# A change to a kernel

A Trainium2 kernel in Tile. Each change is traced through the code before it is run; then its result is given, and at the end why.

## The inputs

From the reference program:

~~~python
D_MODEL = 1024
BATCH = 1
SEQ = 256
DEPTH = 2
N_HEADS = 8
N_KV_HEADS = 2
HEAD_DIM = 64
ATTN_WIDTH = N_HEADS * HEAD_DIM
KV_WIDTH = N_KV_HEADS * HEAD_DIM
WINDOW = 128
ROT_DIM = HEAD_DIM // 4
ROPE_THETA = 500000.0
HGRN_HEADS = 4
HGRN_HEAD_DIM = 128
HGRN_WIDTH = HGRN_HEADS * HGRN_HEAD_DIM
CHUNK = 64
NORM_EPS = 1e-6
MASK_VALUE = -1e30
SPLITS = (ATTN_WIDTH, KV_WIDTH, KV_WIDTH, ATTN_WIDTH,
          HGRN_WIDTH, HGRN_WIDTH, HGRN_WIDTH, HGRN_WIDTH,
          D_MODEL, D_MODEL)
IN_WIDTH = 2 * ATTN_WIDTH + 2 * KV_WIDTH + 4 * HGRN_WIDTH + 2 * D_MODEL
N_MIXERS = 2
N_A = (DEPTH + 1) // 2
N_B = DEPTH // 2
A_HEADS = 16
A_QK_DIM = 64
A_V_DIM = 64
A_KV_RANK = 256
IDX_HEADS = 8
IDX_DIM = 64
TOPK_MAX = 256
A_SPLITS = [A_HEADS * A_QK_DIM,
            A_HEADS * A_QK_DIM + A_KV_RANK,
            A_HEADS * A_QK_DIM + A_KV_RANK + IDX_HEADS * IDX_DIM,
            A_HEADS * A_QK_DIM + A_KV_RANK + IDX_HEADS * IDX_DIM + IDX_DIM]
B_HEADS = 8
def setup_inputs(seed=0):
    out = dict(first_inputs(seed))
    for name, value in second_inputs(seed + 1).items():
        if name != "x":
            out[name + "_2"] = value
    return out
def setup_inputs(seed=0):
    import zlib
    import numpy as np
    out = dict(_drawn_inputs(seed))
    spreads = {}
    factors = {'norm_w': 3.656,
     'attn_sinks': 8.0,
     'hgrn_norm_w': 5.477,
     'lb_logits': 8.0,
     'ada_b_2': 3.616,
     'a_kv_norm_2': 8.0,
     'b_subln_2': 8.0}
    for name, (base, spread) in spreads.items():
        noise = np.random.default_rng([zlib.crc32(name.encode()), seed]).standard_normal(out[name].shape)
        drawn = base * np.exp(spread * noise) if base else spread * noise
        out[name] = __import__('jax').numpy.asarray(drawn.astype(out[name].dtype))
    for name, factor in factors.items():
        out[name] = (out[name] * factor).astype(out[name].dtype)
    return out
~~~

## The kernel

This version passes the check below. Parts that the changes do not touch are left out, as marked.

~~~python
import bisect
import math
from contextlib import ExitStack
import numpy as np
import concourse.bass as bass
import concourse.tile as tile
from concourse import mybir
from concourse._compat import with_exitstack
F32 = mybir.dt.float32
F32R = mybir.dt.float32r
I32 = mybir.dt.int32
AF = mybir.ActivationFunctionType
ALU = mybir.AluOpType
AX = mybir.AxisListType
P = 128
T = 256
D = 1024
KD = D // P
DEPTH = 2
NEG = -1e30
HOLD = 130.0
GAP = 10000.0
HOLDERS = ("V", "S")
LEAD = 300
ADA0, ADA1, ADA2 = 0, 1, (1, 1, 1, 1, 1)
QUIET = (True, False, False, True)
CYCLIC = ("raw", "hi", "lo")
SLOTS = {"raw": 3, "hi": 5, "lo": 5, "s4": 20, "tmp": 4, "s2": 9, "s1": 5, "s16": 48, "bankA": 4, "bankB": 4}
TAKEN = -3e38
DN_ALPHA = (2 * DEPTH) ** 0.25
LAM_INIT = 0.8 - 0.6 * math.exp(-0.3 * 1)
LEVELS = (1, 2, 4, 8, 16, 32, 64)
C_ID = 0
C_WIN = C_ID + P
C_TRI = C_WIN + P
C_TREE = C_TRI + P
C_RST = C_TREE + 64 * len(LEVELS)
C_FREQ = C_RST + 64
C_HOT = C_FREQ + 8
C_ONE = C_HOT + 384
C_END = C_ONE + 1
def host_consts():
    import numpy as np
    c = np.zeros((P, C_END), np.float32)
    p = np.arange(P)
    c[:, C_ID:C_ID + P] = np.eye(P)
    c[:, C_WIN:C_WIN + P] = np.where(p[None, :] > p[:, None], 0.0, NEG)
    c[:, C_TRI:C_TRI + P] = np.where(p[None, :] <= p[:, None], 0.0, NEG)
    r = np.arange(64)
# ... lines 50 to 63 left out
class XT:
    def __init__(self, hi, lo):
        self.parts = hi, lo
    def at(self, part, k, s):
        t = self.parts[part]
        per = t[0].shape[1]
        return t[k // per][:, k % per, s]
    def blk(self, part, k0, n, s):
        t = self.parts[part]
        per = t[0].shape[1]
        return t[k0 // per][:, k0 % per:k0 % per + n, s]
class Logical:
    def __init__(self, plan, cls, shape, dtype, name):
        self.plan, self.cls, self.shape, self.dtype, self.name = plan, cls, tuple(shape), dtype, name
        self.seen = []
        self.users = []
        self.slot = None
        self.real = None
        self.whole = cls.startswith("bank")
        n = 1
        for s in self.shape[1:]:
            n *= s
        idx = np.arange(n).reshape(self.shape[1:])
        self.view = View(self, (0, self.shape[0]), idx, ())
class View:
    def __init__(self, root, parts, idx, steps):
        self.root, self.parts, self.idx, self.steps = root, parts, idx, steps
    @property
    def shape(self):
        return (self.parts[1] - self.parts[0],) + self.idx.shape
    def __getitem__(self, key):
        if not isinstance(key, tuple):
            key = (key,)
        p, rest = key[0], key[1:]
        a, b, _ = p.indices(self.parts[1] - self.parts[0])
        parts = (self.parts[0] + a, self.parts[0] + b)
        return View(self.root, parts, self.idx[rest] if rest else self.idx, self.steps + (("get", key),))
    def bitcast(self, dt):
        return View(self.root, self.parts, self.idx, self.steps + (("bitcast", dt),))
    def to_broadcast(self, shape):
        return View(self.root, self.parts, np.broadcast_to(self.idx, tuple(shape[1:])),
                    self.steps + (("to_broadcast", shape),))
    def rearrange(self, pattern, **sizes):
        left, right = (side.replace("(", " ( ").replace(")", " ) ").split()[1:] for side in pattern.split("->"))
        groups, cur, names = [], None, []
        for tok in left:
            if tok == "(":
                cur = []
            elif tok == ")":
                groups.append(cur)
                cur = None
            elif cur is not None:
                cur.append(tok)
            else:
                groups.append([tok])
        dims = []
        for g, size in zip(groups, self.idx.shape, strict=True):
            known = 1
            for n in g:
                known *= sizes.get(n, 1)
            for n in g:
                dims.append(sizes.get(n, size // known))
                names.append(n)
        out = self.idx.reshape(dims)
        order, merged, cur = [], [], None
        for tok in right:
            if tok == "(":
                cur = []
            elif tok == ")":
                merged.append(cur)
                cur = None
            else:
                order.append(names.index(tok))
                if cur is not None:
                    cur.append(tok)
                else:
# ... lines 140 to 143 left out
        for g in merged:
# ... lines 145 to 147 left out
            shape.append(n)
        return View(self.root, self.parts, out.reshape(shape), self.steps + (("rearrange", (pattern, sizes)),))
    def resolve(self):
        ap = self.root.real
        for kind, arg in self.steps:
            if kind == "get":
                ap = ap[arg]
            elif kind == "rearrange":
                ap = ap.rearrange(arg[0], **arg[1])
            elif kind == "raw":
                ap = arg(ap)
            else:
                ap = getattr(ap, kind)(arg)
        return ap
    def mask(self):
        flat = np.unique(self.idx)
        a, b = int(flat[0]), int(flat[-1]) + 1
        return (a, b, None if b - a == flat.size else flat)
def overlap(x, y):
    (p, m), (q, n) = x, y
    if p[0] >= q[1] or q[0] >= p[1] or m[0] >= n[1] or n[0] >= m[1]:
        return False
    if m[2] is None and n[2] is None:
        return True
    if m[2] is None:
        return bool(((n[2] >= m[0]) & (n[2] < m[1])).any())
    if n[2] is None:
        return bool(((m[2] >= n[0]) & (m[2] < n[1])).any())
    return bool(np.intersect1d(m[2], n[2], assume_unique=True).size)
def covers(x, y):
    (p, m), (q, n) = x, y
    if p[0] > q[0] or p[1] < q[1] or m[0] > n[0] or m[1] < n[1]:
        return False
    if m[2] is None:
        return True
    if n[2] is None:
        return False
    return m[2].size >= n[2].size and bool(np.isin(n[2], m[2], assume_unique=True).all())
class Op:
    __slots__ = ("eng", "call", "args", "kw", "cost", "prio", "preds", "succs", "tiles", "n", "left", "ready", "start", "end",
                 "table", "kind", "begin", "anchor", "due", "late")
WAIT = {("S", "S"): 153.0, ("S", "V"): 142.0, ("S", "PE"): 271.0, ("S", "SP"): 80.0,
        ("V", "S"): 128.0, ("V", "V"): 127.0, ("V", "PE"): 256.0, ("V", "SP"): 80.0,
        ("PE", "S"): 197.0, ("PE", "V"): 196.0, ("PE", "PE"): 0.0, ("PE", "SP"): 140.0,
        ("SP", "S"): 908.0, ("SP", "V"): 908.0, ("SP", "PE"): 978.0, ("SP", "SP"): 908.0}
class Plan:
    WINDOW, COLUMNS = 3413.333, 3060.0
    def __init__(self, slots):
        self.ops = []
        self.tiles = []
        self.slots = slots
        self.anchor = True
        self.names = {}
    def tile(self, cls, shape, dtype, name):
        n = self.names[name] = self.names.get(name, -1) + 1
        t = Logical(self, cls, shape, dtype, f"{name}_{n}")
        self.tiles.append(t)
        return t.view
    def op(self, eng, call, args, kw, outs, ins, cost, table=None, kind=""):
        o = Op()
        o.eng, o.call, o.args, o.kw, o.cost, o.table, o.kind = eng, call, args, kw, cost, table, kind
        o.n = len(self.ops)
        o.anchor = self.anchor
        o.preds, o.succs, o.tiles = set(), [], []
        for views, write in ((ins, False), (outs, True)):
            for v in views:
                t = v.root
                if t not in o.tiles:
                    o.tiles.append(t)
                    t.users.append(o)
                key = ((0, 128), (0, 1 << 30, None)) if t.whole else (v.parts, v.mask())
                keep = []
                for rec in t.seen:
                    q, w, k = rec
                    if q is o:
                        keep.append(rec)
                        continue
                    hit = (write or w or (t.whole and q.eng != eng)) and overlap(key, k)
                    if hit:
                        o.preds.add(q)
                    if not (write and hit and covers(key, k)):
                        keep.append(rec)
                keep.append((o, write, key))
                t.seen = keep
        for q in o.preds:
            q.succs.append(o)
        self.ops.append(o)
        return o
    def after(self, o, q):
        if q is not None and q is not o and q not in o.preds:
            o.preds.add(q)
            q.succs.append(o)
    def deadlines(self, cyclic):
        t = 0.0
        for o in self.ops:
            o.due = o.late = math.inf
            if o.kind == "pe" and o.anchor:
                o.due = t
                t += o.cost
        after = {}
        for c in cyclic:
            ts = [x for x in self.tiles if x.cls == c]
            n = self.slots[c]
            for x, y in zip(ts, ts[n:]):
                for r in x.users:
                    if r.n < y.users[0].n:
                        after.setdefault(r, []).append(y.users[0])
        for o in reversed(self.ops):
            d = o.due
            c = o.cost + (2100.0 if o.kind == "dma" else 0.0)
            for q in o.succs + after.get(o, []):
                d = min(d, q.late - WAIT[o.eng, q.eng] - c)
            o.late = min(d, t)
            o.prio = o.late + 1e-3 * o.n
    def schedule(self, engines, table_cost=1283.0, hwdge=450.0, dma_first=1150.0):
        WINDOW, COLUMNS = self.WINDOW, self.COLUMNS
        self.deadlines(CYCLIC)
        passed = {}
        full = [False, 0]
        def pe_end(s, cost, cols):
            per = cols / cost
            while cost > 1e-6:
                k = int(s / WINDOW + 1e-9)
                while full[1] < k:
                    full[0] = passed.get(full[1], 0.0) >= COLUMNS
                    full[1] += 1
                rate = 1.0 if full[0] else 0.5
                d = min(cost / rate, (k + 1) * WINDOW - s)
                passed[k] = passed.get(k, 0.0) + d * rate * per
                cost -= d * rate
                s += d
            return s
        free = {e: 0.0 for e in engines}
        table = None
        dma_free = hw_free = 0.0
        slot_free = {c: [(0.0, i) for i in range(n)] for c, n in self.slots.items()}
        ready = {e: [] for e in engines}
        for o in self.ops:
            o.left = len(o.preds)
            o.ready = 0.0
            if not o.left:
                ready[o.eng].append(o)
        tile_end = {}
        order = []
        waiting = {c: [] for c in self.slots}
        for k, t in enumerate(self.tiles):
            t.k = k
            t.left = len(t.users)
            if t.left:
                waiting[t.cls].append(k)
        total = len(self.ops)
        cand = {e: None for e in engines}
        def best(e):
            f = free[e]
            lst = ready[e]
            pick, pstart, pkey = None, None, None
            earliest = None
            c = []
            for o in lst:
                s = o.ready if o.ready > f else f
                ok = True
                for t in o.tiles:
                    if t.slot is None:
                        sf = slot_free[t.cls]
                        older = bisect.bisect_left(waiting[t.cls], t.k)
                        if len(sf) <= older:
                            ok = False
                            break
                        when = min(sf)[0]
                        if when > s:
                            s = when
                if not ok:
                    continue
                if o.table is not None and o.table != table and e == "S":
                    c.append((s, o, True))
                else:
                    c.append((s, o, False))
                if earliest is None or s < earliest:
                    earliest = s
            if not c:
                return None
            for s, o, sw in c:
                if s <= earliest + 1.0:
                    if pick is None or o.prio < pkey:
                        pick, pstart, pkey = o, s, o.prio
            if HOLD and e in HOLDERS:
                first, lim = pstart, pkey - GAP
                for s, o, sw in c:
                    if o.prio < lim and s <= first + HOLD and s < first + pick.cost:
                        pick, pstart, lim = o, s, o.prio
            return (pstart, pick)
        dirty = set(engines)
        while len(order) < total:
            for e in dirty:
                cand[e] = best(e)
            dirty = set()
            e = None
            for x in engines:
                if cand[x] is not None and (e is None or cand[x][0] < cand[e][0]):
                    e = x
            if e is None:
                blocked = [(o.n, o.call, [t.name for t in o.tiles if t.slot is None]) for x in engines for o in ready[x]]
                raise RuntimeError(f"the plan is stuck: {sorted(blocked)[:20]}")
            s, o = cand[e]
            for t in o.tiles:
                if t.slot is None:
                    sf = slot_free[t.cls]
                    usable = [x for x in sf if x[0] <= s + 1e-9]
                    x = max(usable)
                    sf.remove(x)
                    t.slot = x[1]
                    w = waiting[t.cls]
                    w.pop(bisect.bisect_left(w, t.k))
                    dirty.update(engines)
            cost = o.cost
            if e == "S" and o.table is not None and o.table != table:
                table = o.table
                cost += table_cost
            o.start = s
            if o.kind == "dma":
                hw_free = max(hw_free, s) + hwdge
                free[e] = max(s + 30.0, hw_free - hwdge)
                begin = max(hw_free + dma_first - hwdge, dma_free)
                dma_free = begin + cost
                o.begin, o.end = begin, dma_free
            elif o.kind == "pe":
                free[e] = o.end = pe_end(s, cost, o.table)
            else:
                o.end = s + cost
                free[e] = o.end
            ready[e].remove(o)
            order.append(o)
            dirty.add(e)
            for t in o.tiles:
                t.left -= 1
                tile_end[t] = max(tile_end.get(t, 0.0), o.end)
                if t.left == 0:
                    slot_free[t.cls].append((tile_end[t] + (200.0 if t.whole else 130.0), t.slot))
                    dirty.update(engines)
            for q in o.succs:
                q.left -= 1
                q.ready = max(q.ready, o.end + WAIT[e, q.eng])
                if q.left == 0:
                    ready[q.eng].append(q)
                    dirty.add(q.eng)
        order.sort(key=lambda o: (o.start, o.n))
        self.order = order
        return max(o.end for o in order)
    def emit(self, make):
        for o in self.order:
            for t in o.tiles:
                if t.real is None:
                    t.real = make(t)
            res = lambda v: v.resolve() if isinstance(v, View) else v
            o.call(*[res(v) for v in o.args], **{k: res(v) for k, v in o.kw.items()})
class Recorder:
    def __init__(self, plan, eng, real, cost):
        self._p, self._e, self._r, self._c = plan, eng, real, cost
    def __getattr__(self, name):
        def record(*args, **kw):
            views = [v for v in args if isinstance(v, View)] + [v for v in kw.values() if isinstance(v, View)]
            outs = [args[0]] if isinstance(args[0], View) else []
            if isinstance(kw.get("accum_out"), View):
                outs.append(kw["accum_out"])
            if name == "tensor_tensor_reduce":
                outs.append(args[-1])
            ins = [v for v in views if not any(v is o for o in outs)]
            ins += [v for v in args[1:] if isinstance(v, View) and any(v is o for o in outs) and v not in ins]
            if name == "copy_predicated":
                ins.append(args[0])
            cost, table, kind = self._c(name, args, kw)
            return self._p.op(self._e, getattr(self._r, name), args, kw, outs, ins, cost, table, kind)
        return record
TABLES = {AF.Exp: "exp", AF.Sigmoid: "sigmoid", AF.Ln: "ln", AF.Sin: "sin"}
def free_size(v):
    n = 1
    for s in v.shape[1:]:
        n *= s
    return n
def cost_vector(name, args, kw):
    n = free_size(args[0])
    psum = any(isinstance(v, View) and v.root.whole for v in args)
    if name in ("tensor_reduce", "max", "reduce_max"):
        c = 65 + free_size(args[1]) / 0.96
    elif name == "tensor_scalar":
        c = 68 + n / (0.96 if psum else 1.92) + 63 * sum(isinstance(v, View) for v in args[2:4])
    elif name == "tensor_copy":
        c = 68 + n / (0.96 if psum else 1.92)
    elif name == "scalar_tensor_tensor":
        c = 68 + n / 0.96 + 63 * isinstance(args[2], View)
    elif name == "reciprocal":
        c = 65 + 8 * n / 0.96
    elif name == "memset":
        c = 65 + n / 1.92
    elif name == "tensor_tensor_reduce":
        c = 76 + n / 0.96
    else:
        c = 68 + n / 0.96
    return c, None, ""
def cost_scalar(name, args, kw):
    n = free_size(args[0])
    c = (51 if args[1].root.whole else 94) + n / 1.2
    c += 93 * ("accum_out" in kw) + 93 * sum(isinstance(kw.get(k), View) for k in ("scale", "bias"))
    return c, TABLES.get(args[2]), ""
def cost_tensor(name, args, kw):
    if name == "transpose":
        return 107.0, 256.0, "pe"
    n = free_size(args[2])
    share = args[1].shape[0] / 128.0
    if args[1].root.dtype == F32R:
        return 2 + max(n, 256) / 2.4, n * share, "pe"
    return 4 + max(4 * n, 512) / 2.4, 4 * n * share, "pe"
def cost_dma(name, args, kw):
    v = args[0] if isinstance(args[0], View) else args[1]
    run = min(x.shape[-1] for x in args if hasattr(x, "shape"))
    return free_size(v) * 4 * v.shape[0] / 360.0 * (2 if run < 128 else 1), None, "dma"
def raw_view(v, fn):
    return View(v.root, v.parts, v.idx, v.steps + (("raw", fn),))
def rows(ap, off, n, parts=P):
    return bass.AP(tensor=ap.tensor, offset=ap.offset + off, ap=[[0, parts], [1, n]])
def record(nc, plan, a, out, dbg):
    slots = plan.slots
    V = Recorder(plan, "V", nc.vector, cost_vector)
    S = Recorder(plan, "S", nc.scalar, cost_scalar)
    PE = Recorder(plan, "PE", nc.tensor, cost_tensor)
    SP = Recorder(plan, "SP", nc.sync, cost_dma)
    def fixed(shape, dt, name):
        cls = "fixed_" + name
        slots[cls] = 1
        return plan.tile(cls, shape, dt, name)
    def dram(shape, name):
        cls = "dram"
        slots[cls] = slots.get(cls, 0) + 1
        return plan.tile(cls, shape, F32, name)
    def big(name, dt=F32):
        return plan.tile("s4", [P, 1024], dt, name)
    def tmpE(name):
        return plan.tile("tmp", [P, 1024], F32, name)
    tmpW = tmpE
    def half(name, dt=F32):
        return plan.tile("s2", [P, 512], dt, name)
    def small(name, n=16, dt=F32):
        return plan.tile("s16" if n <= 16 else "s1", [P, n], dt, name)
    def bankA(name):
        return plan.tile("bankA", [P, 512], F32, name)
    def bankB(name):
        return plan.tile("bankB", [P, 512], F32, name)
    def tt(o, x, y, op):
        return V.tensor_tensor(o, x, y, op=op)
    def stt(o, x, s, y, op0, op1, **kw):
        return V.scalar_tensor_tensor(o, x, s, y, op0=op0, op1=op1, **kw)
    def ts(o, x, s1, s2_, op0, op1=None):
        if op1 is None:
            return V.tensor_scalar(o, x, s1, None, op0=op0)
        return V.tensor_scalar(o, x, s1, s2_, op0=op0, op1=op1)
    def act(o, x, f, **kw):
        return S.activation(o, x, f, **kw)
    def later_load(dst, src):
        q = plan.ops[max(0, len(plan.ops) - 1 - LEAD)]
        plan.after(SP.dma_start(dst, src), q)
    def mm(o, l, r, first, last=False):
        return PE.matmul(o, l, r, start=first, stop=last, skip_group_check=True)
    def dump(name, ap):
        if name in dbg:
            SP.dma_start(dbg[name], ap)
    MUL, ADD, SUB, MAX, MIN = ALU.mult, ALU.add, ALU.subtract, ALU.max, ALU.min
# ... lines 514 to 519 left out
    def wunit(src, k, n, name):
        raw = plan.tile("raw", [P, 2048], F32, "raw")
        rv = raw[:, :k * n].rearrange("p (k n) -> p k n", k=k)
        SP.dma_start(rv, src)
        return split(rv, k, n, name)
    def split(rv, k, n, name):
        per = 1024 // n
        outs = []
        for k0 in range(0, k, per):
            kk = min(per, k - k0)
            hi = plan.tile("hi", [P, 1024], F32R, "whi")
            lo = plan.tile("lo", [P, 1024], F32R, "wlo")
            h = hi[:, :kk * n].rearrange("p (k n) -> p k n", k=kk)
            l = lo[:, :kk * n].rearrange("p (k n) -> p k n", k=kk)
            act(h, rv[:, k0:k0 + kk], AF.Copy)
            tt(l, rv[:, k0:k0 + kk], h.bitcast(F32), SUB)
            outs += [(h[:, j], l[:, j]) for j in range(kk)]
        return outs
    def wcols(w, nk, c0, n, name):
        wv = w.rearrange("(k p) n -> p k n", p=P)
        per = max(1, 2048 // n)
        res = []
        for k0 in range(0, nk, per):
            kk = min(per, nk - k0)
            res += wunit(wv[:, k0:k0 + kk, c0:c0 + n], kk, n, name)
            background(1)
        return res
    def mm3_tok(o, xT, k, tb, w, first, last):
        s = slice(tb * P, tb * P + P)
        mm(o, xT.at(0, k, s), w[0], first)
        mm(o, xT.at(0, k, s), w[1], False)
        mm(o, xT.at(1, k, s), w[0], False, last)
    def mm3_feat(o, wh, wl, xT, k, s, first, last):
        mm(o, wh, xT.at(0, k, s), first)
        mm(o, wh, xT.at(1, k, s), False)
        mm(o, wl, xT.at(0, k, s), False, last)
    def gemm_tok(xT, ws, n, evac):
        nk = len(ws)
        for tb in range(2):
            o = bankA("gt")
            for k in range(nk):
                mm3_tok(o[:, :n], xT, k, tb, ws[k], k == 0, k == nk - 1)
            evac(tb, o[:, :n])
    def gemm_feat(xT, ws, n, evac):
        nk = len(ws)
        for c in range(0, n // P, 2):
            o = bankA("gf").rearrange("p (c t) -> p c t", c=2)
            for cc in range(2):
                cs = slice((c + cc) * P, (c + cc + 1) * P)
                for k in range(nk):
                    mm3_feat(o[:, cc], ws[k][0][:, cs], ws[k][1][:, cs], xT, k, slice(0, T),
                             cc == 0 and k == 0, False)
            evac(c // 2, o)
    def gemm_out(w, xT, evac):
        acc = [[bankA("go") for _ in range(2)] for _ in range(2)]
        for kh in range(2):
            ws = [wunit(w.rearrange("(k p) n -> p k n", p=P)[:, 4 * kh:4 * kh + 4, 512 * ch:512 * ch + 512], 4, 512,
                        "wo") for ch in range(2)]
            background(2)
            for i in range(4):
                tb, ch = (i % 2, i // 2) if kh == 0 else (i // 2, i % 2)
                for k in range(4):
                    mm3_tok(acc[tb][ch], xT, 4 * kh + k, tb, ws[ch][k], kh == 0 and k == 0, kh == 1 and k == 3)
        for tb in range(2):
            evac(tb, acc[tb])
    def new_xT(name, nk=8):
        return XT(*([big(f"{name}{w}{i}", F32R).rearrange("p (k t) -> p k t", k=4) for i in range(nk // 4)]
                    for w in "hl"))
    def new_xT4(name):
        return new_xT(name, 4)
    def to_xT(src, xT, k0, tb, n=4, dst=None):
        o = bankB("tr").rearrange("p (k t) -> p k t", k=4)
        for j in range(n):
            PE.transpose(o[:, j], src[:, j * P:(j + 1) * P], ident)
        s = slice(tb * P, tb * P + P)
        put_xT(o[:, :n], xT, k0, n, s)
    def to_xT_affine(src, xT, k0, tb, A, B=None):
# ... lines 597 to 602 left out
        for j in range(4):
            sc = A[:, k0 + j:k0 + j + 1]
            sh = None if B is None else B[:, k0 + j:k0 + j + 1]
            if k0 == 0:
                if B is None:
                    ts(f[:, j], o[:, j], sc, None, MUL)
                else:
                    ts(f[:, j], o[:, j], sc, sh, MUL, ADD)
            elif B is None:
                act(f[:, j], o[:, j], AF.Copy, scale=sc)
            else:
                act(f[:, j], o[:, j], AF.Identity, scale=sc, bias=sh)
        act(hi, f, AF.Copy)
        tt(lo, f, hi.bitcast(F32), SUB)
    def put_xT(src, xT, k0, n, s):
        hi = xT.blk(0, k0, n, s)
        act(hi, src, AF.Copy)
        tt(xT.blk(1, k0, n, s), src, hi.bitcast(F32), SUB)
    def rsqrt(dst, ssq, n, scale, eps):
        v = small("rv", 8)[:, :n]
        y = small("ry", 8)[:, :n]
        t = small("rt", 8)[:, :n]
        b = small("rb", 8, I32)[:, :n]
        s26 = 2.0 ** 26
        ts(v, ssq, scale * s26, eps * s26, MUL, ADD)
        ts(b, v.bitcast(I32), 1, None, ALU.logical_shift_right)
        ts(y.bitcast(I32), b, -1.0, float(0xDF3759DF - 2 ** 32), MUL, ADD)
        for i, c in enumerate((3.0, 12.0, 768.0)):
            if n == 1:
# ... lines 632 to 636 left out
    pending = []
    quiet = [False]
    derived = set()
    def background(n, force=False):
        for _ in range(n):
            if pending and (force or not quiet[0]):
                go = pending.pop(0)
                if go is not None:
                    go()
    def need(what):
        while what not in derived:
            background(1, True)
    xsrc = a["x"].rearrange("o (b p) d -> p (o b) d", p=P)
    SP.dma_start(x[:, 0], xsrc[:, 0])
# ... lines 651 to 653 left out
    VG, VB, VF, VC, VL, VN = 0, 32, 64, 72, 80, 88
# ... lines 655 to 661 left out
    SP.dma_start(vec2[:96], bass.AP(tensor=s.tensor, offset=s.offset, ap=[[P, 96], [1, P]]))
    pos_i = fixed([P, 2], I32, "pos_i")
    SP.dma_start(pos_i, a["positions"].rearrange("o (b p) -> p (o b)", p=P))
    sinkr = fixed([P, 2, 8], F32, "sinkr")
# ... lines 666 to 691 left out
    CC = fixed([P, 2, 16], F32, "CC")
    SS = fixed([P, 2, 16], F32, "SS")
# ... lines 694 to 699 left out
    MAGIC = 1.5 * 2.0 ** 23
# ... lines 701 to 705 left out
        for _ in range(3):
# ... lines 707 to 711 left out
    hs = small("hs").rearrange("p (b f) -> p b f", b=2)
    act(hs, ang, AF.Sin, scale=0.5)
    act(SS[:, :, 8:16], ang, AF.Sin)
    tt(hs, hs, hs, MUL)
# ... lines 716 to 722 left out
    SH_T, SC_T, G_T, SH_C, SC_C, G_C = range(6)
    def ada_split(l, sp):
        accs = {}
        def unit(u):
            def go():
                raw = plan.tile("raw", [P, 2048], F32, "raw")
# ... lines 729 to 740 left out
                if u == 3:
                    o = bankB("ad")
                    plan.anchor = False
                    for j in range(8):
                        PE.matmul(o[:, j:j + 1], acc[:, j * P:(j + 1) * P], one, start=j == 0, stop=True,
                                  skip_group_check=True)
                    plan.anchor = True
                    tt(modc[l][:, sp], o[:, :8], col2[:, l * 48 + sp * 8:l * 48 + sp * 8 + 8], ADD)
            return go
# ... lines 750 to 753 left out
    def derive_aff(l, i):
        c = modc[l]
        sc, sh = (SC_T, SH_T) if i == 0 else (SC_C, SH_C)
        def go():
            derived.add(("aff", l, i))
            if i == 0 and l == 0:
                stt(affA[l][:, i], c[:, sc], 1.0, col1[:, VF:VF + 8], ADD, MUL)
                V.tensor_copy(affB[l][:, i], c[:, sh])
                return
            n = 16 * l + 8 * i - 8 if i == 0 else 16 * l
            stt(affA[l][:, i], c[:, sc], 1.0, col1[:, VG + n:VG + n + 8], ADD, MUL)
            stt(affB[l][:, i], c[:, sc], 1.0, col1[:, VB + n:VB + n + 8], ADD, MUL)
            tt(affB[l][:, i], affB[l][:, i], c[:, sh], ADD)
        return go
    def derive_g(l, i):
        def go():
            derived.add(("g", l, i))
            d = small("gp1", 8)
            ts(d, modc[l][:, G_T if i == 0 else G_C], 1.0, None, ADD)
            o = bankB("dr")
            plan.anchor = False
            PE.transpose(o[:8, :P], d, ident)
            plan.anchor = True
            r = small("drow", P)
            V.tensor_copy(r[:8], o[:8, :P])
            SP.dma_start(grow_d[l][i], r[:8])
        return go
    def g_row(l, i):
        need(("g", l, i))
        t = big("grow")
        later_load(t, raw_view(grow_d[l][i], lambda ap: bass.AP(tensor=ap.tensor, offset=ap.offset, ap=[[0, P], [1, D]])))
        return t
    def in_row(ap, off, name, n=D):
        t = big(name)
        later_load(t[:, :n], rows(ap, off, n))
        return t
    def ada(l, sps, then, spacing):
        us = [u for sp in sps for u in ada_split(l, sp)]
        for u in us:
            pending.extend([None] * spacing + [u])
        pending.extend(then)
# ... lines 795 to 798 left out
    def softmax_group(banks, biases, nh, nk, den, nm, name, sink=None, pre=None):
# ... lines 800 to 809 left out
        n = 2 * nh
        if sink is None:
            ts(nm[:, :n], mx[:, :n], -1.0, None, MUL)
        else:
# ... lines 814 to 819 left out
    def transpose_probs(ps, nh, nk, name):
        res = {}
        todo = [(2 * i + j, kb) for i in range(nh) for j in range(2) for kb in range(nk // P)]
        for g in range(0, len(todo), 4):
# ... lines 824 to 828 left out
            if (g // 4) % 2:
                act(pt[:, :w], o[:, :w], AF.Copy)
            else:
                V.tensor_copy(pt[:, :w], o[:, :w])
# ... lines 833 to 835 left out
    def normed(tb):
        ssq = small("ssq", 8)
        h = tmpE("h")
        act(h, x[:, tb], AF.Square, accum_out=ssq[:, :1])
        rs = small("rs", 8)
        rsqrt(rs[:, :1], ssq[:, :1], 1, 1.0 / D, 1e-6)
        ts(h, x[:, tb], rs[:, :1], None, MUL)
        return h, rs
    def silu_tok(ws, xT, name):
        t = big(name)
        def evac(tb, o):
            d = t[:, tb * 512:(tb + 1) * 512]
            act(d, o, AF.Sigmoid)
            tt(d, d, o, MUL)
        gemm_tok(xT, ws, 512, evac)
        return t
    def first_layer(l):
# ... lines 853 to 861 left out
        def evac_v(tb, o):
            act(vh[:, tb * 512:(tb + 1) * 512], o, AF.Copy)
        gemm_tok(xT, wcols(w, KD, 2304, 512, "i"), 512, evac_v)
        quiet[0] = True
        kin, lf, qin = big("kin"), tmpW("lf"), big("qin")
        v4 = lambda t: t.rearrange("p (h t) -> p h t", h=4)
        def evac_f(c, o):
            d = slice(2 * c, 2 * c + 2)
            act(v4(lf)[:, d], o, AF.Sigmoid)
            act(v4(kin)[:, d], o, AF.Sigmoid, scale=-1.0)
            for h in range(2 * c, 2 * c + 2):
                ts(v4(lf)[:, h], v4(lf)[:, h], oml[:, l, h:h + 1], lb[:, l, h:h + 1], MUL, ADD)
                ts(v4(kin)[:, h], v4(kin)[:, h], oml[:, l, h:h + 1], None, MUL)
        gemm_feat(xT, wcols(w, KD, 1792, 512, "f"), 512, evac_f)
        def evac_q(c, o):
            d = slice(2 * c, 2 * c + 2)
            act(v4(qin)[:, d], o, AF.Sigmoid)
            tt(v4(qin)[:, d], v4(qin)[:, d], o, MUL)
        gemm_feat(xT, wcols(w, KD, 1280, 512, "q"), 512, evac_q)
        tiny = tmpE("tiny")
        BIG = 2.0 ** 80
# ... lines 883 to 894 left out
        AT = big("AT")
# ... lines 896 to 903 left out
        def pairs(t, m_):
            return t.rearrange("p (n two m) -> p n two m", two=2, m=m_)
        for li, m_ in enumerate(LEVELS):
            E = tmpE("E")
            W = tmpW("W")
# ... lines 909 to 914 left out
            else:
                act(Ev[:, :, 1], Gv[:, :, 1], AF.Copy)
            act(E, E, AF.Exp)
            tt(Wv[:, :, 0], Ev[:, :, 0], pairs(kin, m_)[:, :, 0], MUL)
# ... lines 919 to 921 left out
            for g in range(8):
                right = Wg[:, g].rearrange("p (n two m) -> p n two m", two=2, m=m_)[:, :, 1]
                mm(o[:, g].rearrange("p (n m) -> p n m", m=m_), Wg[:, g], right, g == 0, g == 7)
            mask = cst[:, C_TREE + 64 * li:C_TREE + 64 * li + 64].bitcast(I32)
            for b2 in range(2):
                gs = slice(4 * b2, 4 * b2 + 4)
# ... lines 928 to 930 left out
        E = tmpE("E")
        W = tmpW("W")
        g4 = lambda t: t.rearrange("p (h c r) -> p h c r", h=4, c=4)
        Gv, Ev = g4(Gc), g4(E)
        end = lambda c: Gv[:, :, c, 63:64].to_broadcast([P, 4, 64])
        tt(Ev[:, :, 1], end(1), Gv[:, :, 1], SUB)
        tt(Ev[:, :, 0], end(0), Gv[:, :, 0], SUB)
# ... lines 938 to 947 left out
        AX_ = half("AX")
        act(AX_, o.rearrange("p h t -> p (h t)"), AF.Copy)
        dump(f"AT{l}", AT)
        gg = silu_tok(wcols(w, KD, 2816, 512, "g"), xT, "gg")
# ... lines 952 to 954 left out
        for tb in range(2):
            o = bankB("oh")
            first = True
            for h in range(4):
                oc = o[:, h * P:(h + 1) * P]
                mm(oc, ATv[:, 2 * h + tb], vh[:, tb * 512 + h * P:tb * 512 + (h + 1) * P], first, tb == 0)
                first = False
                if tb == 1:
                    mm(oc, AX_[:, h * P:(h + 1) * P], vh[:, h * P:(h + 1) * P], False, True)
            sq = half("sq")
            act(sq, o, AF.Square)
            r4 = small("r4", 8)
            V.tensor_reduce(r4[:, :4], sq.rearrange("p (h d) -> p h d", h=4), AX.X, ADD)
# ... lines 968 to 979 left out
        def evac_aq(tb, o):
            act(qkv[tb][:, :512], o, AF.Copy, scale=0.125)
        gemm_tok(xT, wq, 512, evac_aq)
        def evac_kv(tb, o):
            act(qkv[tb][:, 512:768], o, AF.Copy)
        gemm_tok(xT, wcols(w, KD, 512, 256, "kv"), 256, evac_kv)
        zz = silu_tok(wcols(w, KD, 768, 512, "z"), xT, "zz")
        qT = big("qT").rearrange("p (i t) -> p i t", i=4)
        kT = half("kT").rearrange("p (i t) -> p i t", i=2)
        for tb in range(2):
# ... lines 990 to 1000 left out
            for i in range(4):
                PE.transpose(o[:, i * P:(i + 1) * P], qkv[tb][:, i * P:(i + 1) * P], ident)
            act(qT[:, :, tb * P:(tb + 1) * P], o.rearrange("p (i t) -> p i t", i=4), AF.Copy)
            o = bankB("tk")
            for g in range(2):
                PE.transpose(o[:, g * P:(g + 1) * P], kd[:, g].rearrange("p e d -> p (e d)"), ident)
            act(kT[:, :, tb * P:(tb + 1) * P], o[:, :2 * P].rearrange("p (i t) -> p i t", i=2), AF.Copy)
        nsink = small("nsink", 8)
        ts(nsink, sinkr[:, l], -1.0, None, MUL)
        aT = new_xT4("aT")
        for tb in range(2):
# ... lines 1012 to 1014 left out
            groups = [(0, 4)] if tb == 0 else [(0, 2), (2, 4)]
            firsto = True
            for p0, p1 in groups:
                nh = p1 - p0
# ... lines 1019 to 1024 left out
                hs_ = slice(2 * p0, 2 * p1)
                ps = softmax_group(banks, lambda j, i: winm[:, 2 * P - nk:], nh, nk, den, nm, "a",
                                   sink=nsink[:, hs_])
                es = small("es", 8)
# ... lines 1029 to 1033 left out
                for c in range(2 * nh):
                    h = 2 * p0 + c
                    for kb in range(nk // P):
                        mm(o_ps[:, h * 64:(h + 1) * 64], pT[c, kb],
                           qkv[kb][:, 640 + 64 * (h // 4):704 + 64 * (h // 4)], firsto, kb == nk // P - 1)
                        firsto = False
            ao = half("ao")
            tt(ao.rearrange("p (h d) -> p h d", d=64), o_ps.rearrange("p (h d) -> p h d", d=64),
# ... lines 1042 to 1051 left out
                def evac_g(c, o):
                    act(gt[:, 2 * c:2 * c + 2], o, AF.Copy)
# ... lines 1054 to 1074 left out
        def evac_o(tb, banks):
            for ch in range(2):
                xs = x[:, tb, 512 * ch:512 * ch + 512]
                tt(xs, xs, banks[ch], ADD)
        gemm_out(a["w_out"][l], mT, evac_o)
        dump(f"x{l}", x)
    def relative_bias():
        o = bankB("rb")
        q = plan.ops[-1]
        plan.after(PE.matmul(o[:16, :384], relx[:33], cst[:33, C_HOT:C_HOT + 384], start=True, stop=True), q)
        grow = half("grow")[:16, :384]
        V.tensor_copy(grow, o[:16, :384])
        skew = dram([16, P, 384], "skew")
        SP.dma_start(skew, grow[:, None, :].to_broadcast([16, P, 384]))
        return skew
# ... lines 1090 to 1144 left out
    def out_proj(w, mT, l, xT):
        quiet[0] = QUIET[1 + 2 * l]
        need(("aff", l, 1))
        g1 = g_row(l, 0)
        gr, br = in_row(a["ln_g_2"], (2 * l) * D, "lng"), in_row(a["ln_b_2"], (2 * l) * D, "lnb")
        gemm_out(w, mT, lambda tb, banks: layer_norm(tb, banks, g1, gr, br, xT, affA[l][:, 1], affB[l][:, 1]))
    def mlp(l, xT, xT_next):
# ... lines 1152 to 1195 left out
        A, B = (None, None) if last else (affA[l + 1][:, 0], affB[l + 1][:, 0])
        for tb in range(2):
            layer_norm(tb, acc[tb], g1, gr, br, xT_next, A, B)
    def dsa(xT, mT):
# ... lines 1200 to 1221 left out
        for k0 in (0, 4):
            raw = plan.tile("raw", [P, 2048], F32, "raw")
# ... lines 1224 to 1230 left out
        def evac_iq(tb, o):
            iq = half("iq")
            act(iq, o, AF.Copy)
            o2 = bankB("ti")
            for i in range(4):
                PE.transpose(o2[:, i * P:(i + 1) * P], iq[:, i * P:(i + 1) * P], ident)
            act(iqT[:, :, tb * P:(tb + 1) * P], o2.rearrange("p (i t) -> p i t", i=4), AF.Copy)
# ... lines 1238 to 1278 left out
        raw = plan.tile("raw", [P, 2048], F32, "raw")
        ukr = raw.rearrange("p (i r) -> p i r", i=8)
        SP.dma_start(ukr, uk)
        for q in range(2):
            wt = []
            for rc in range(2):
# ... lines 1285 to 1287 left out
                hi = plan.tile("hi", [P, 1024], F32R, "whi")[:, :512]
                lo = plan.tile("lo", [P, 1024], F32R, "wlo")[:, :512]
# ... lines 1290 to 1292 left out
            def evac_k(c, o):
                act(kT[q][:, 2 * c:2 * c + 2], o, AF.Copy)
# ... lines 1295 to 1297 left out
        raw = plan.tile("raw", [P, 2048], F32, "raw")
# ... lines 1299 to 1304 left out
            def evac_vv(tb, o):
                act(vt[tb][:, cs], o, AF.Copy)
# ... lines 1307 to 1310 left out
            def evac_q(c, o):
                act(qT[hg][:, 2 * c:2 * c + 2], o, AF.Copy, scale=0.125)
# ... lines 1313 to 1375 left out
            def evac_vv(tb, o):
                act(vt[tb][:, cs], o, AF.Copy)
            gemm_tok(xT, wcols(w, KD, 2048 + 512 * ch, 512, "bv"), 512, evac_vv)
        for hg in range(2):
            def evac_q(c, o):
                act(qT[hg][:, 2 * c:2 * c + 2], o, AF.Copy, scale=0.125)
            def evac_k(c, o):
                act(kT[hg][:, 2 * c:2 * c + 2], o, AF.Copy)
# ... lines 1384 to 1449 left out
def kernel_body(ctx: ExitStack, tc: tile.TileContext, a, out, dbg=None):
    nc = tc.nc
    plan = Plan(dict(SLOTS))
    record(nc, plan, a, out, dbg or {})
    plan.time = plan.schedule(("PE", "V", "S", "SP"))
    if dbg is not None:
        dbg["plan"] = plan
    sb = ctx.enter_context(tc.tile_pool(name="sb", bufs=1))
    ps = ctx.enter_context(tc.tile_pool(name="ps", bufs=1, space=bass.MemoryType.PSUM))
    dp = ctx.enter_context(tc.tile_pool(name="dp", bufs=1, space=bass.MemoryType.DRAM))
    ctx.enter_context(tc.manual_schedule())
    def make(t):
        pool = ps if t.whole else dp if t.cls == "dram" else sb
        tag = t.name if t.cls == "dram" else f"{t.cls}_{t.slot}"
        return pool.tile(list(t.shape), t.dtype, name=t.name, tag=tag, bufs=1)
    plan.emit(make)
_INS = ["x", "positions", "norm_w", "w_in", "attn_sinks", "hgrn_norm_w", "w_up_attn", "w_up_hgrn", "w_out",
# ... lines 1467 to 1469 left out
def kernel(**inputs):
# ... lines 1471 to 1477 left out
    for name in _INS + ["consts"]:
        arr = host_consts() if name == "consts" else _np.ascontiguousarray(inputs[name])
        arrays[f"in_{name}_dram"] = arr
        aps[name] = nc.dram_tensor(f"in_{name}_dram", arr.shape, _mybir.dt.from_np(arr.dtype),
                                   kind="ExternalInput").ap()
    out = nc.dram_tensor("out_0_dram", (1, T, D), _mybir.dt.float32, kind="ExternalOutput").ap()
# ... lines 1484 to 1488 left out
~~~

## The check

Each version is built for the chip and then run in the instruction-level simulator with its race detector on. The run must end, and the outputs must be finite and agree with the reference within bounds. A version can fail by a data race, a semaphore race, a deadlock, NaN or inf, wrong values, a read of memory that it has not written, or a refusal by the build. The simulator fills memory that was never written with NaN and refuses most reads of bytes that still belong to an earlier tile. Tile gives a tile its slot at its first write; tiles of one tag take their slots in the order in which the code first writes them, while other ready work may be reordered; a deadlock over slots is found when the kernel is built.

## Change 1, to the kernel above

~~~diff
--- before.py
+++ after.py
@@ -22,6 +22,7 @@
 GAP = 10000.0
 HOLDERS = ("V", "S")
 LEAD = 300
+FLEX = 29
 ADA0, ADA1, ADA2 = 0, 1, (1, 1, 1, 1, 1)
 QUIET = (True, False, False, True)
 CYCLIC = ("raw", "hi", "lo")
@@ -185,7 +186,7 @@
     return m[2].size >= n[2].size and bool(np.isin(n[2], m[2], assume_unique=True).all())
 class Op:
     __slots__ = ("eng", "call", "args", "kw", "cost", "prio", "preds", "succs", "tiles", "n", "left", "ready", "start", "end",
-                 "table", "kind", "begin", "anchor", "due", "late")
+                 "table", "kind", "begin", "anchor", "due", "late", "other", "sums")
 WAIT = {("S", "S"): 153.0, ("S", "V"): 142.0, ("S", "PE"): 271.0, ("S", "SP"): 80.0,
         ("V", "S"): 128.0, ("V", "V"): 127.0, ("V", "PE"): 256.0, ("V", "SP"): 80.0,
         ("PE", "S"): 197.0, ("PE", "V"): 196.0, ("PE", "PE"): 0.0, ("PE", "SP"): 140.0,
@@ -203,8 +204,10 @@
         t = Logical(self, cls, shape, dtype, f"{name}_{n}")
         self.tiles.append(t)
         return t.view
-    def op(self, eng, call, args, kw, outs, ins, cost, table=None, kind=""):
+    def op(self, eng, call, args, kw, outs, ins, cost, table=None, kind="", other=None):
         o = Op()
+        o.other = other
+        o.sums = kind == "pe" and kw.get("start") is False
         o.eng, o.call, o.args, o.kw, o.cost, o.table, o.kind = eng, call, args, kw, cost, table, kind
         o.n = len(self.ops)
         o.anchor = self.anchor
@@ -222,7 +225,11 @@
                     if q is o:
                         keep.append(rec)
                         continue
-                    hit = (write or w or (t.whole and q.eng != eng)) and overlap(key, k)
+                    if o.sums and q.sums:
+                        keep.append(rec)
+                        continue
+                    hit = write or w or (t.whole and (q.eng != eng or q.other or other))
+                    hit = hit and overlap(key, k)
                     if hit:
                         o.preds.add(q)
                     if not (write and hit and covers(key, k)):
@@ -282,11 +289,18 @@
         dma_free = hw_free = 0.0
         slot_free = {c: [(0.0, i) for i in range(n)] for c, n in self.slots.items()}
         ready = {e: [] for e in engines}
+        def offer(o):
+            ready[o.eng].append(o)
+            dirty.add(o.eng)
+            if o.other:
+                ready[o.other[0]].append(o)
+                dirty.add(o.other[0])
+        dirty = set(engines)
         for o in self.ops:
             o.left = len(o.preds)
             o.ready = 0.0
             if not o.left:
-                ready[o.eng].append(o)
+                offer(o)
         tile_end = {}
         order = []
         waiting = {c: [] for c in self.slots}
@@ -318,25 +332,21 @@
                             s = when
                 if not ok:
                     continue
-                if o.table is not None and o.table != table and e == "S":
-                    c.append((s, o, True))
-                else:
-                    c.append((s, o, False))
+                c.append((s, o))
                 if earliest is None or s < earliest:
                     earliest = s
             if not c:
                 return None
-            for s, o, sw in c:
+            for s, o in c:
                 if s <= earliest + 1.0:
                     if pick is None or o.prio < pkey:
                         pick, pstart, pkey = o, s, o.prio
             if HOLD and e in HOLDERS:
                 first, lim = pstart, pkey - GAP
-                for s, o, sw in c:
+                for s, o in c:
                     if o.prio < lim and s <= first + HOLD and s < first + pick.cost:
                         pick, pstart, lim = o, s, o.prio
             return (pstart, pick)
-        dirty = set(engines)
         while len(order) < total:
             for e in dirty:
                 cand[e] = best(e)
@@ -349,6 +359,13 @@
                 blocked = [(o.n, o.call, [t.name for t in o.tiles if t.slot is None]) for x in engines for o in ready[x]]
                 raise RuntimeError(f"the plan is stuck: {sorted(blocked)[:20]}")
             s, o = cand[e]
+            if o.other:
+                for x in (o.eng, o.other[0]):
+                    if x != e:
+                        ready[x].remove(o)
+                        dirty.add(x)
+                if e != o.eng:
+                    o.eng, o.call, o.args, o.kw, o.cost, o.table = o.other
             for t in o.tiles:
                 if t.slot is None:
                     sf = slot_free[t.cls]
@@ -388,8 +405,7 @@
                 q.left -= 1
                 q.ready = max(q.ready, o.end + WAIT[e, q.eng])
                 if q.left == 0:
-                    ready[q.eng].append(q)
-                    dirty.add(q.eng)
+                    offer(q)
         order.sort(key=lambda o: (o.start, o.n))
         self.order = order
         return max(o.end for o in order)
@@ -401,8 +417,9 @@
             res = lambda v: v.resolve() if isinstance(v, View) else v
             o.call(*[res(v) for v in o.args], **{k: res(v) for k, v in o.kw.items()})
 class Recorder:
-    def __init__(self, plan, eng, real, cost):
+    def __init__(self, plan, eng, real, cost, twin=None):
         self._p, self._e, self._r, self._c = plan, eng, real, cost
+        self.twin = twin or (lambda *_: None)
     def __getattr__(self, name):
         def record(*args, **kw):
             views = [v for v in args if isinstance(v, View)] + [v for v in kw.values() if isinstance(v, View)]
@@ -416,8 +433,31 @@
             if name == "copy_predicated":
                 ins.append(args[0])
             cost, table, kind = self._c(name, args, kw)
-            return self._p.op(self._e, getattr(self._r, name), args, kw, outs, ins, cost, table, kind)
+            return self._p.op(self._e, getattr(self._r, name), args, kw, outs, ins, cost, table, kind,
+                              self.twin(name, args, kw))
         return record
+def vector_twin(scalar):
+    def twin(name, args, kw):
+        if FLEX & 1 and name == "tensor_copy" and all(v.root.dtype != I32 for v in args):
+            a = (args[0], args[1], AF.Copy)
+            return ("S", scalar.activation, a, {}) + cost_scalar("activation", a, {})[:2]
+    return twin
+def scalar_twin(vector):
+    def twin(name, args, kw):
+        if any(k != "scale" or isinstance(v, View) for k, v in kw.items()):
+            return None
+        if args[2] == AF.Copy and not kw and FLEX & (2 if args[1].root.whole else 32):
+            name, a, k = "tensor_copy", args[:2], {}
+        elif args[2] == AF.Copy and kw and FLEX & 4:
+            name, a, k = "tensor_scalar", (args[0], args[1], kw["scale"], None), {"op0": ALU.mult}
+        elif args[2] == AF.Relu and not kw and FLEX & 8:
+            name, a, k = "tensor_scalar", (args[0], args[1], 0.0, None), {"op0": ALU.max}
+        elif args[2] == AF.Square and not kw and not args[1].root.whole and FLEX & 16:
+            name, a, k = "tensor_tensor", (args[0], args[1], args[1]), {"op": ALU.mult}
+        else:
+            return None
+        return ("V", getattr(vector, name), a, k) + cost_vector(name, a, k)[:2]
+    return twin
 TABLES = {AF.Exp: "exp", AF.Sigmoid: "sigmoid", AF.Ln: "ln", AF.Sin: "sin"}
 def free_size(v):
     n = 1
@@ -467,8 +507,8 @@
     return bass.AP(tensor=ap.tensor, offset=ap.offset + off, ap=[[0, parts], [1, n]])
 def record(nc, plan, a, out, dbg):
     slots = plan.slots
-    V = Recorder(plan, "V", nc.vector, cost_vector)
-    S = Recorder(plan, "S", nc.scalar, cost_scalar)
+    V = Recorder(plan, "V", nc.vector, cost_vector, vector_twin(nc.scalar))
+    S = Recorder(plan, "S", nc.scalar, cost_scalar, scalar_twin(nc.vector))
     PE = Recorder(plan, "PE", nc.tensor, cost_tensor)
     SP = Recorder(plan, "SP", nc.sync, cost_dma)
     def fixed(shape, dt, name):
~~~

### Trace

1. The hunks in order.
 - `FLEX = 29` is added. Its set bits are 1, 4, 8 and 16; bits 2 and 32 are clear.
 - `Op` gains the slots `other` and `sums`.
 - `Plan.op` takes `other` and sets `o.sums = kind == "pe" and kw.get("start") is False`.
 - The dependency loop skips a pair in which both ops have `sums`. For whole (PSUM) tiles it adds an edge when either op has a twin.
 - `schedule` gains `offer`, which puts an op on two ready lists; `dirty` moves up; `best` drops an unused flag.
 - On a pick, the op leaves the other list and may take on its twin's engine, call, arguments, cost and table.
 - `Recorder`, `vector_twin`, `scalar_twin` and the construction of V and S supply the twins. No slot count, tag or shape changes.

2. Twin tuples. `("S", scalar.activation, a, {}) + cost_scalar(...)[:2]` has six items. The unpacking `o.eng, o.call, o.args, o.kw, o.cost, o.table = o.other` takes six, and the V form has six too. `ready[x].remove(o)` removes the op from the list not used, and the later `ready[e].remove(o)` from the one used. Nothing issues twice. `dirty = set()` rebinds the same cell that `offer` closes over, so the marks are seen.

3. Operands of each twin.
 - Bit 1: a vector `tensor_copy` becomes an ACTIVATE Copy, except where an I32 root is involved. Both engines read and write SBUF and may read PSUM, and the computation is fp32 on both.
 - Bit 4: `act(qkv[tb][:, :512], o, AF.Copy, scale=0.125)` becomes `tensor_scalar(o, x, 0.125, None, op0=mult)`, which has one PSUM tensor input and is legal. A View scale returns None, so `to_xT_affine` keeps its engine choice.
 - Bit 8: Relu becomes max with 0.0, the same value.
 - Bit 16: Square becomes `tensor_tensor` of one view with itself. `not args[1].root.whole` keeps out PSUM, where the Trainium skill (PSUM) says a second PSUM input reads as zeros. The two SBUF inputs start in the same quadrant, so the cross-quadrant hang does not apply. The Square with `accum_out` in `normed` returns None.
 - Bit 2 is clear, so `act(hi, src, AF.Copy)` from PSUM stays on S.

4. Two engines on one bank. Does a flexible reader beside another reader lose its order? Recording sees the original engine only, but `t.whole and (q.eng != eng or q.other or other)` is true whenever either can move. All pairs with a movable op are ordered by an edge, so bank conflicts are closed on the plan side.

5. Does a tie in `order.sort(key=lambda o: (o.start, o.n))` turn an edge round? A successor's ready time is the predecessor's end plus WAIT, and every cost is above zero. Even PE to PE with WAIT 0.0 starts later. The emitted order respects every edge that exists.

6. Now the edges that no longer exist. Take `gemm_tok`, one bank, n = 512, k = 0:
 - M0: `mm(o, xT.at(0, k, s), w[0], first)` has start True, so sums False. `t.seen` becomes [M0].
 - M1: start False, sums True. Against M0 the skip fails, `hit` is true, and M0 enters `preds`. The key is whole-bank on both sides, so `covers` returns True and `if not (write and hit and covers(key, k))` drops M0. `t.seen` becomes [M1].
 - M2: start False. The only record is M1, both are sums, and the `continue` is taken. M2 gets no edge to M1, and none to M0, which is no longer recorded.
 - A middle trip, k = 4, first matmul: records M1 to M11 are all sums, so there is no edge on the bank.
 - The last, M23: the same, with stop True.
 - The evacuation reads the bank and gets edges to M1 to M23, and to M0 through M1. The reader is complete.

7. So only M1 is held behind the clearing matmul. Before the change M2 hung on M1, and so on down the chain. Does anything else keep M2 to M23 behind M0? The slot test `len(sf) <= older` concerns older tiles only, and the tile takes its slot from whichever user is picked first. The remaining force is priority: M0's `due` is the earliest and its `late` is bounded by M1's. Priority decides only between candidates with `s <= earliest + 1.0`, however, and PE is not in `HOLDERS`. A sum that is ready more than 1 ns before M0 on an idle PE is taken first.

8. Can a sum be ready before its start? Several places were tried.
 - Weight stream: `split` makes hi and lo in k order from DMAs in order, so k = 0 normally leads.
 - `pT` in the attention: group 0 is copied by V or now S, group 1 by S only. With 107 ns transposes group 0 finishes near 601 + 256 = 857 ns, and group 1 near 428 + 478 + 271 = 1177 ns. The order usually holds.
 - `to_xT_affine`: k0 = 0 is scaled on V by four `ts` of 68 + 133 + 126 = 327 ns, about 1310 in all. k0 = 4 is scaled on S by four `act` of 51 + 107 + 186 = 344 ns, about 1376. The lead of k0 = 0 is about 430 to 500 ns. One 1024-wide vector op costs 68 + 1067 = 1135 ns, so a V busy with the other token block's normalisation can turn this round. Then xT for k = 4..7 is ready first. With five hi slots of two k each at n = 512, all eight k of the waiting weights can already be split, so M12 is a candidate before M0.
 The lines of `layer_norm` are left out, so the exact alignment cannot be fixed.

9. What happens if it turns round? Tile sees the emitted order: M12 first, then M0. Both are on PE, which completes in issue order, so no race arises. The Trainium skill (PSUM) states that a matmul without `first_mm` adds where the bit is set and overwrites where clear, and that `first_mm` clears the bank's bits over the written quadrants and overwrites. M12's product is overwritten by M0 and lost. In a bank split by columns, as in `o_ps` or the second `cc` of `gemm_feat`, an early sum may add to a stale value, or its partial may be overwritten by the next one. The result is finite and wrong. An early stop flag has no observable effect.

10. Correction to the weight given in step 8: the inversion is not forced by program order. Priorities favour the start, so a lucky plan would still be right. The plan is deterministic, but there are many accumulation groups across two layers of the first model and two of the second. Each needs its start to be ready no later than any of its sums.

11. Weighing. The twins are legal operand by operand, the flexible bank edges hold, and no deadlock source is seen, since edges were only removed inside banks or added forwards in recording order. The one real fault is the loss of the start edge after M1, through the `covers` drop. It is possible on a given plan rather than certain. If met, it gives lost partial sums: wrong values.

Verdict before the run: it gives wrong values (chance of passing: 45 in 100).

### Result

The version read memory that it had not written, or went out of bounds.

~~~text
RuntimeError: Attempt to read data for psum tensor gt_20_4536 (id: 156) accessed memory that's potentially conflicting with
  - go_7_4329 (line 1504, id: 149)
~~~

## Trying a fix

Steps 6 to 9 found it: only M1 keeps the edge to M0. Tile gt_20_4536 is the later bank tile, go_7_4329 the earlier owner of its bytes; a sum placed before its start reads them. Each sum needs the start's record, which M1 must not drop.

~~~diff
--- before.py
+++ after.py
@@ -233,5 +233,5 @@
                     if hit:
                         o.preds.add(q)
-                    if not (write and hit and covers(key, k)):
+                    if o.sums or not (write and hit and covers(key, k)):
                         keep.append(rec)
                 keep.append((o, write, key))
~~~

A sum now drops no record, so every later sum meets the start, and any reader recorded between, and takes an edge to it; sums stay free among themselves. The next full write still clears the list. The added edges all point forward in recording order, so they form no cycle. The plan changes, which leaves a small risk of stuck slots, or of a fault in a twin that the stopped run never reached. Chance of passing: 88 in 100.

The patched version passed the check.

The pass bears out the cause: with each sum ordered behind its start, the refused read is gone; the patched version was not run on a chip. The patch cures the fault at its source and gives up only orders in which a sum precedes its start or a reader of its bank recorded before it; sums still commute and the twins stay. One tracker line serves every bank, so no other place needs mending. The run tested the twins together, which proves no single one.

## Why change 1 failed

A matmul with `start` False adds where the written-bit is set, so it must run after the `start` matmul that clears the bits of its bank. Before the change, each sum took an edge to the one recorded before it, and that chain reached the start even though `covers` had dropped the start's record. Letting sums commute cut the chain and left the drop in place.

A chip would be harmed (not run). The Trainium skill's page on PSUM says a matmul without `first_mm` adds where the bit is set, and that `first_mm` then clears the bits and overwrites. In a bank with one group, as in `gemm_tok`, the early product would be lost.

The trace in hindsight. Steps 6 and 7 reach the real cause. Step 9's "The result is finite and wrong" and step 11's "wrong values" went wrong on how it shows under the check. Step 9 followed "M12's product is overwritten by M0 and lost" to the final value, without asking what M12 itself does when it runs. M12 would be the first access to a newly slotted bank, and its accumulate reads the old tile's bytes before any output is compared. The check as stated refuses such a read.

Step 8's "lead of k0 = 0 is about 430 to 500 ns" is given without its sum. It fits the 428 ns of four earlier transposes plus the 68 ns between 1308 and 1376, which holds for the end of the scaling alone. The `act(hi, f, AF.Copy)` of k0 = 0 shares S with the scaling of k0 = 4, so the lead of the finished xT can differ. Its `pT` times both leave out the PE-to-reader WAIT of 196 or 197 ns, though the difference of about 320 ns stands. Step 10's "Each needs its start to be ready no later than any of its sums" is too strict: where the PE is busy until both are ready, both could start at the same time, and by step 7 priority decides.

To carry over. When a dependency tracker is changed to let accumulating matmuls commute, check that each one keeps a path of edges to the start matmul, direct or through other ops, after covered records are pruned. If one can run first in a reused PSUM bank, ask what its accumulate reads before asking what value comes out.
